# A change to a kernel

A Trainium2 kernel in raw Bass. Each change is traced through the code before it is run; then its result is given, and at the end why.

## The inputs

From the reference program:

~~~python
D_MODEL = 1024
BATCH = 1
SEQ = 512
DEPTH = 1
CHUNK = 64
N_META = 16
Q_BLOCK = 128
ATT_HEADS = 8
ATT_HEAD_DIM = 64
ATT_WIDTH = ATT_HEADS * ATT_HEAD_DIM
SSM_WIDTH = 512
SSM_GROUP = 16
SSM_GROUPS = SSM_WIDTH // SSM_GROUP
SSM_STATE = 64
N_BRANCHES = 2
IN_COLS = 3 * ATT_WIDTH + ATT_HEADS + SSM_WIDTH + N_BRANCHES * D_MODEL
SPLIT_IDX = [ATT_WIDTH, 2 * ATT_WIDTH, 3 * ATT_WIDTH, 3 * ATT_WIDTH + ATT_HEADS,
             3 * ATT_WIDTH + ATT_HEADS + SSM_WIDTH]
PEER_HEADS = 8
N_KEYS = 128
N_EXPERTS = N_KEYS * N_KEYS
PEER_TOPK = 16
KEY_DIM = 256
HALF_KEY = KEY_DIM // 2
RMS_EPS = 1e-6
NEG_INF = -1e30
kernel_name = "hybrid_fox_s5_peer_block"
~~~

The reference program's inputs, by name, type and shape:

~~~text
x: float32 [1, 512, 1024]
meta_tokens: float32 [16, 1024]
mix_norm_g: float32 [1, 1024]
w_in: float32 [1, 1024, 4104]
b_forget: float32 [1, 8]
b_gate: float32 [1, 2048]
w_att_branch: float32 [1, 512, 1024]
ssm_a_re: float32 [1, 32, 64]
ssm_a_im: float32 [1, 32, 64]
ssm_log_dt: float32 [1, 32]
ssm_b_re: float32 [1, 32, 64, 16]
ssm_b_im: float32 [1, 32, 64, 16]
ssm_c_re: float32 [1, 32, 16, 64]
ssm_c_im: float32 [1, 32, 16, 64]
ssm_d: float32 [1, 32, 16]
w_glu_val: float32 [1, 512, 1024]
w_glu_gate: float32 [1, 512, 1024]
w_out: float32 [1, 1024, 1024]
ffn_norm_g: float32 [1, 1024]
w_query: float32 [1, 1024, 2048]
sub_keys: float32 [1, 8, 2, 128, 128]
expert_u: float32 [1, 16384, 1024]
expert_v: float32 [1, 16384, 1024]
out_norm_g: float32 [1024]
~~~

## The kernel

This version passes the check below. Parts that the changes do not touch are left out, as marked.

~~~python
from contextlib import ExitStack
import math
import concourse.bass as bass
from concourse import mybir
ALU = mybir.AluOpType
ACT = mybir.ActivationFunctionType
AX = mybir.AxisListType
F32 = mybir.dt.float32
BF16 = mybir.dt.bfloat16
U32 = mybir.dt.uint32
F32R = mybir.dt.float32r
P = 128
D = 1024
DC = D // P
META = 16
SEQ = 512
L = META + SEQ
TT = SEQ // P
HEADS = 8
DH = 64
AW = HEADS * DH
AC = AW // P
SW = 512
SC = SW // P
GROUPS = 32
GCH = 16
ST = 64
NT = GROUPS * ST // P
PH = 8
HK = 2 * PH
NKEY = 128
TOPK = 16
HALF = SEQ // 2
EPS = 1e-6
NEG = -1e30
X0 = 512 - META
TWO_PI_HI = 6.28125
TWO_PI_LO = 2.0 * math.pi - 6.28125
ROUND = 1.5 * 2.0 ** 23
G_WORDS = P * HALF
RING = 8
SMALL_LOADS = 12
SLOT = 1024
O_COS, O_SIN = 0, NT * L
O_WOUT, O_SCORE = NT * L, 0
O_KT = 2 * NT * L
O_QT = O_KT + AC * L
O_MERGED = O_KT
O_VX = O_QT + AC * SEQ
O_VM = O_VX + TT * AW
O_ATT = O_VM + AW
O_WV = O_ATT + AC * SEQ
O_Z = O_WV
O_KEYS = O_Z + SC * SEQ
O_P = O_KEYS
O_PT = O_P + 2 * L
O_TOPK = O_KT
CAND = TOPK + 7 * 8 + 8
O_U = O_WV + DC * AW
O_SMALL = O_U + SC * L
TEMP = 6 * L + 2 * SEQ
def hybrid_program(nc, x, meta, g_mix, g_ffn, g_out, w_u, w_k, w_q, w_v, w_f, w_g, b_f, b_g, w_att, w_val,
                   w_gg, w_out, a_re, a_im, log_dt, b_re, b_im, c_re, c_im, d_skip, w_query, keys,
                   expert_u, expert_v, out):
    order = [("hn", i) for i in range(TT + 1)]
    order += [("u", c) for c in range(SC)] + [("B", 0), ("B", 1), ("f", 0)] + [("k", c) for c in range(AC)]
    order += [("q", c) for c in range(AC)] + [("v", i) for i in range(TT + 1)]
    alone = len(order)
    units = [(j, hp) for j in range(TT) for hp in range(AC)]
    order += [("bu_re", 0), ("bu_im", 0)]
    for i in range(NT + 1):
# ... lines 72 to 77 left out
        if i >= 1:
            order += [("gate", i - 1)]
        if i + 1 < NT:
            order += [("bu_re", i + 1), ("bu_im", i + 1)]
# ... lines 82 to 84 left out
    for c in range(DC):
        order += [("att", c), ("gg", c), ("val", c)]
    for i in range(TT + 1):
        order += ([("wout", i)] if i < TT else []) + ([("hn2", i - 1)] if i else [])
    for n in range(HK + 1):
        order += ([("qry", n)] if n < HK else []) + ([("sc", n - 1)] if n else [])
    order += [("idx", a) for a in range(3)]
    place, held, turns = {}, [0] * 4, 0
    for n, name in enumerate(order):
        if name[0] in ("bu_re", "bu_im"):
            p = 2 if name[0] == "bu_re" else 3
        elif alone <= n < together:
            p, turns = turns % 2, turns + 1
        else:
            p = n % 4
        place[name] = (p, held[p])
        held[p] += 1
    with ExitStack() as ctx:
        sb = lambda name, shape, dt=F32: ctx.enter_context(nc.sbuf_tensor(name, shape, dt))
        sem = lambda name: ctx.enter_context(nc.semaphore(name))
        gate_all = sb("gate_all", [P, G_WORDS])
        chosen = sb("chosen", [P, 3, SEQ])
        cd = sb("cd", [P, 2, NT, 32])
        iota = sb("iota", [P, P])
        zerob = sb("zerob", [P, 512], BF16)
        gmix = sb("gmix", [P, DC])
        gffn = sb("gffn", [P, DC])
        bgate = sb("bgate", [P, 2 * DC])
        dsk = sb("dsk", [P, SC])
        bfg = sb("bfg", [HEADS, 1])
        wf = sb("wf", [P, DC, HEADS])
        dskip = sb("dskip", [P, SC, 32])
        st = sb("st", [P, 64])
        with ExitStack() as mixer:
            hnT = mixer.enter_context(nc.sbuf_tensor("hnT", [P, DC, L], F32))
            ring = mixer.enter_context(nc.sbuf_tensor("ring", [P, RING, SLOT], F32))
            temp = mixer.enter_context(nc.sbuf_tensor("temp", [P, TEMP], F32))
            ident = mixer.enter_context(nc.sbuf_tensor("ident", [P, P], F32))
            identb = mixer.enter_context(nc.sbuf_tensor("identb", [P, P], BF16))
            maskb = mixer.enter_context(nc.sbuf_tensor("maskb", [P, P], BF16))
        raw = sb("raw", [P, 4, SLOT])
        h1s = sb("h1s", [P, 2, D])
        act = sb("act", [P, 2, HALF])
        wfull = sb("wfull", [P, HALF])
        hn_hi, hn_lo = sb("hn_hi", [P, DC, HALF], F32R), sb("hn_lo", [P, DC, HALF], F32R)
        u_hi, u_lo = sb("u_hi", [P, 2, SLOT], F32R), sb("u_lo", [P, SLOT], F32R)
        v_hi, v_lo = sb("v_hi", [P, SLOT], F32R), sb("v_lo", [P, SLOT], F32R)
        w_hi, w_lo = sb("w_hi", [P, 2, HALF], F32R), sb("w_lo", [P, 2, HALF], F32R)
        keys_chosen = chosen[:, 0, :].bitcast(BF16).rearrange("p (a t) -> p a t", a=2)
        numbers = chosen[:, 1, 0:HALF].bitcast(BF16).rearrange("p (e t) -> p e t", t=4)
        marks = raw[:, 3, :].bitcast(BF16).rearrange("p (a b e t) -> p a b e t", a=2, b=2, t=4)
        oh1 = raw[:, 2, :].rearrange("p (b t e) -> p b t e", b=2, t=4)
        oh2 = [v[:, b * 512:(b + 1) * 512].rearrange("p (t e) -> p t e", t=4) for v in (v_hi, v_lo) for b in range(2)]
        hn_raw = raw[:, 0:2, :].rearrange("p a (c t) -> p (a c) t", t=HALF)
        hn2_dram = nc.dram_tensor("hn2_dram", [2, P, DC * HALF], F32, kind="Internal").ap()
        h1_dram = nc.dram_tensor("h1_dram", [TT, P, D], F32, kind="Internal").ap()
        pairs = [ctx.enter_context(nc.psum_tensor(f"pair{p}", [P, 1024], F32)) for p in range(4)]
        def region(off, *shape):
            n = 1
            for s in shape:
                n *= s
            v = gate_all[:, off:off + n]
            if len(shape) == 1:
                return v
            if len(shape) == 2:
                return v.rearrange("p (a b) -> p a b", a=shape[0])
            if len(shape) == 3:
                return v.rearrange("p (a b c) -> p a b c", a=shape[0], b=shape[1])
            return v.rearrange("p (a b c d) -> p a b c d", a=shape[0], b=shape[1], c=shape[2])
        ecos, esin = region(O_COS, NT, L), region(O_SIN, NT, L)
        wout = region(O_WOUT, DC, D)
        score = region(O_SCORE, HK, TT, NKEY)
        kT, qT = region(O_KT, AC, L), region(O_QT, AC, SEQ)
        merged = region(O_MERGED, DC, SEQ)
        vx, vm = region(O_VX, TT, AW), region(O_VM, AW)
        attT, wv = region(O_ATT, AC, SEQ), region(O_WV, DC, AW)
        zT, keysT = region(O_Z, SC, SEQ), region(O_KEYS, HK, NKEY)
        prob = region(O_P, 2, L)
        probT = [region(O_PT, 5, P), ring[:, 5, 0:5 * P].rearrange("p (a b) -> p a b", a=5)]
        gates = ecos[:, :, 0:SEQ]
        uT = region(O_U, SC, L)
        fgate = region(O_ATT, 2, L)
        small = region(O_SMALL, 34, NT)
        G = region(0, P, HALF)
# ... lines 169 to 213 left out
        numbers_ready = sem("numbers_ready")
        oh1_marked, oh2_marked, oh1_ready, oh2_ready, onehot_free = (
            sem("oh1_marked"), sem("oh2_marked"), sem("oh1_ready"), sem("oh2_ready"), sem("onehot_free"))
        gmat_filled, gmat_free = sem("gmat_filled"), sem("gmat_free")
        u_product, v_product = sem("u_product"), sem("v_product")
# ... lines 219 to 247 left out
        def vacant(eng, name):
            p, k = place[name]
            if k:
                eng.wait_ge(psum_drained[p], k)
        def filled(eng, name):
            p, k = place[name]
            eng.wait_ge(psum_filled[p], k + 1)
        def drained(eng, name):
            p, k = place[name]
            eng.wait_ge(psum_drained[p], k + 1)
# ... lines 258 to 267 left out
        NW = 5
        wslot = {(a, b): (n % NW, 16 * (n // NW + 1)) for n, (a, b, _) in enumerate(wloads)}
        def weights(name):
            return ring[:, wslot[name][0], :].rearrange("p (k m) -> p k m", m=P)
        NLOAD = 15
        block = ctx.enter_context(nc.Block())
        @block.sync
        def _(sp):
# ... lines 276 to 285 left out
            def load_w(n):
                a, b, src = wloads[n]
                s = n % NW
                if n >= NW:
                    filled(sp, wloads[n - NW][:2])
                size = src.shape[1]
                sp.dma_start(ring[:, s, 0:size], src).then_inc(ring_landed[s], 16)
# ... lines 293 to 325 left out
            for hf in range(2):
# ... lines 327 to 331 left out
                def load_u(s, row, n):
                    sp.wait_ge(u_split, n + 1)
                    sp.dma_start(raw[:, s, :], expert_u[row].rearrange("a p n -> p (a n)")).then_inc(u_landed[s], 16)
                def load_v(s, row, n):
                    sp.wait_ge(v_split, n + 1)
                    sp.dma_start(raw[:, 2 + s, :], expert_v[row].rearrange("a p n -> p (a n)")).then_inc(v_landed[s], 16)
                for s in range(2):
                    load_u(s, slice(s, s + 1), half + s)
                sp.wait_ge(onehot_free, 4 + (hf + 1) * (HALF // 4))
                for s in range(2):
                    load_v(s, slice(s, s + 1), half + s)
# ... lines 343 to 352 left out
        def _(pool):
            steps = [0]
            def chain(ins):
                steps[0] += 1
                ins.then_inc(pool_step, 1)
                pool.wait_ge(pool_step, steps[0])
# ... lines 359 to 363 left out
            chain(pool.affine_select(out=maskb[:], in_=maskb[:], compare_op=ALU.is_ge, fill=NEG, base=0,
                                     pattern=[[-1, P]], channel_multiplier=1))
            chain(pool.iota(iota[:], [[1, P]], base=0, channel_multiplier=0, allow_small_or_imprecise_dtypes=True))
            chain(pool.memset(zerob[:], 0.0))
            pool.memset(cd[:], 0.0).then_inc(consts_ready, 1)
            pool.memset(ecos[:, :, 0:1], 1.0)
# ... lines 370 to 375 left out
            while n < L:
# ... lines 377 to 380 left out
                for a in range(0, NT, per):
                    b = a + per
                    tmp = ptmp[:, 0:per * m].rearrange("p (a b) -> p a b", a=per)
                    bc = cn[:, a:b].unsqueeze(2).to_broadcast([P, per, m])
                    bs = sn[:, a:b].unsqueeze(2).to_broadcast([P, per, m])
                    src_c, src_s = ecos[:, a:b, 0:m], esin[:, a:b, 0:m]
                    dst_c, dst_s = ecos[:, a:b, n:n + m], esin[:, a:b, n:n + m]
# ... lines 388 to 416 left out
            for h in range(PH + 1):
                if h >= 1:
                    pool.wait_ge(eighths_ready, h)
                    e, r = partf[:, 0], partf[:, 1]
                    pool.tensor_scalar(is9, e, float(CAND // 8 - 1), None, ALU.is_equal)
                    pool.tensor_scalar(row8, e, -1.0, 0.0, ALU.add, ALU.max)
                    chain(pool.tensor_scalar(is1, e, 1.0, 8.0, ALU.is_equal, ALU.mult))
                    chain(pool.tensor_tensor(is9, is9, r, ALU.mult))
                    flat = lambda v: v.rearrange("p i k -> p (i k)")
# ... lines 426 to 428 left out
                if h < PH:
                    pool.wait_ge(lists_ready, h + 1)
                    a, b, c = topv[:, 2 * h], topv[:, 2 * h + 1], cand[h % 2]
                    pool.tensor_tensor(c[:, :, 0:TOPK], a[:, :, 0:1].to_broadcast([P, TT, TOPK]), b, ALU.add)
                    pool.tensor_tensor(c[:, :, TOPK:CAND - 8].rearrange("p i (a b) -> p i a b", a=7),
                                       a[:, :, 1:8].unsqueeze(3).to_broadcast([P, TT, 7, 8]),
                                       b[:, :, 0:8].unsqueeze(2).to_broadcast([P, TT, 7, 8]), ALU.add)
                    pool.tensor_tensor(c[:, :, CAND - 8:CAND], a[:, :, 8:16], b[:, :, 0:1].to_broadcast([P, TT, 8]),
                                       ALU.add).then_inc(cand_ready, 1)
                if h >= 1:
                    for a in range(2 if h < PH else 1):
                        k = 2 * (h - 1) + a
                        pool.wait_ge(places_ready, k + 1)
                        index = topf[:, k].rearrange("p i w -> p w i").unsqueeze(3).to_broadcast([P, TOPK, TT, TOPK])
                        by_tile = pick[a].rearrange("p w (i k) -> p w i k", i=TT)
                        chain(pool.tensor_tensor(by_tile, by_tile, index, ALU.mult))
                        chain(pool.tensor_tensor(pick[a][:, 0:8], pick[a][:, 0:8], pick[a][:, 8:16], ALU.add))
                        pool.tensor_tensor(pick[a][:, 0:4], pick[a][:, 0:4], pick[a][:, 4:8], ALU.add).then_inc(pick_done, 1)
            for p in range(3):
                drained(pool, ("idx", p))
            def gate_rows(hf):
                with pool.Fori(0, HALF // 16) as it:
                    for b in range(4):
                        g = it * 4 + b + hf * (HALF // 4)
                        pool.wait_ge(oh1_marked, g + 1)
                        pool.wait_ge(onehot_free, g + 3)
                        gate = chosen[:, 2, bass.ds(it * 16 + b * 4 + hf * HALF, 4)].unsqueeze(2).to_broadcast([P, 4, P])
                        pool.tensor_tensor(oh1[:, b % 2], marks[:, 0, b % 2].rearrange("p e t -> p t e"), gate, ALU.mult)\
                            .then_inc(oh1_ready, 1)
            pool.sem_inc(oh1_ready, 2)
            gate_rows(0)
            pool.wait_ge(h1_stored, 16 * TT)
            for hf in range(2):
                if hf:
                    pool.wait_ge(out_stored, 2 * 16)
                for i in range(2):
                    pool.dma_start(h1s[:, i], h1_dram[hf * 2 + i]).then_inc(h1_landed[i], 16)
                if hf == 0:
                    gate_rows(1)
                for i in range(2):
                    pool.wait_ge(out_ready, hf * 2 + i + 1)
                    pool.dma_start(out[(hf * 2 + i) * P:(hf * 2 + i + 1) * P, :], h1s[:, i]).then_inc(out_stored, 16)
            pool.wait_ge(out_stored, 16 * TT)
        @block.tensor
        def _(pe):
            pe.wait_ge(consts_ready, 1)
            def transposes(name, i, src, rows):
                vacant(pe, name)
                for c in range(DC):
                    mm = pe.transpose(pair(name)[:, c * P:c * P + rows], src[0:rows, c * P:(c + 1) * P], ident[0:rows, 0:rows])
                mm.then_inc(full_sem(name), 1)
            for i in range(TT + 1):
                pe.wait_ge(hn_ready, i + 1)
# ... lines 482 to 485 left out
            def project(name, rhs, kc, cols):
                vacant(pe, name)
                s, v = wslot[name]
                pe.wait_ge(ring_landed[s], v)
                w = weights(name)
                for (dst, lo, hi) in cols:
                    for c in range(kc):
                        mm = pe.matmul(pair(name)[:, dst:dst + hi - lo], w[:, c, :], rhs[:, c, lo:hi],
                                       start=(c == 0), stop=(c == kc - 1))
                mm.then_inc(full_sem(name), 1)
            both = [(X0, 0, META), (512, META, L)]
            for c in range(SC):
                project(("u", c), hnT, DC, both)
            pe.wait_ge(bd_ready, 1)
            for a in range(2):
                vacant(pe, ("B", a))
                for q in range(4):
                    mm = pe.transpose(pair(("B", a))[:, q * P:(q + 1) * P],
                                      bd[:, a, 4 * q:4 * q + 4, :].rearrange("p a b -> p (a b)"), ident[:])
                mm.then_inc(full_sem(("B", a)), 1)
            pe.wait_ge(loaded, 16 * SMALL_LOADS)
            vacant(pe, ("f", 0))
            for dst, lo, hi in both:
                for c in range(DC):
                    mm = pe.matmul(pair(("f", 0))[0:HEADS, dst:dst + hi - lo], wf[:, c, :], hnT[:, c, lo:hi],
                                   start=(c == 0), stop=(c == DC - 1))
            mm.then_inc(full_sem(("f", 0)), 1)
            for c in range(AC):
                project(("k", c), hnT, DC, both)
# ... lines 515 to 517 left out
            for i in range(TT + 1):
                vacant(pe, ("v", i))
                lo, n = (0, META) if i == 0 else (META + (i - 1) * P, P)
                for c in range(DC):
                    mm = pe.matmul(pair(("v", i))[0:n, 0:AW], hnT[:, c, lo:lo + n], wv[:, c, :],
                                   start=(c == 0), stop=(c == DC - 1))
                mm.then_inc(full_sem(("v", i)), 1)
            for a in range(2):
                drained(pe, ("B", a))
            for c in range(SC):
                drained(pe, ("u", c))
            pe.wait_ge(dskip_ready, 1)
            def b_times_u(i):
                q = 32 * (i % 4)
                for a, kind in enumerate(("bu_re", "bu_im")):
                    name = (kind, i)
                    vacant(pe, name)
                    for dst, lo, hi in both:
                        mm = pe.matmul(pair(name)[:, dst:dst + hi - lo], bT[q:q + 32, a, i // 4, :],
                                       uT[q:q + 32, i // 4, lo:hi], start=True, stop=True)
                    mm.then_inc(full_sem(name), 1)
            def c_times_x(i):
                name = ("y", i)
                vacant(pe, name)
                q = 32 * (i % 4)
                y = pair(name)[q:q + 32, 0:SEQ]
                pe.matmul(y, dskip[q:q + 32, i // 4, :], uT[q:q + 32, i // 4, META:L], start=True, stop=False)
                pe.wait_ge(state_ready, i + 1)
                pe.matmul(y, cd[:, 0, i, :], xs[0], start=False, stop=False)
                pe.matmul(y, cd[:, 1, i, :], xs[1], start=False, stop=True).then_inc(full_sem(name), 1)
            def logits(j, hp):
                keys_x = (j + 1) * P
                for h in (2 * hp, 2 * hp + 1):
# ... lines 551 to 555 left out
                    S = pair(name)
                    pe.matmul(S[:, X0:512], q, kT[b:b + 64, hp, 0:META], start=True, stop=False)
                    pe.matmul(S[:, X0:512], eh, ncum[:, 0:META], start=False, stop=True)
                    pe.matmul(S[:, 512:512 + keys_x], q, kT[b:b + 64, hp, META:META + keys_x], start=True, stop=False)
                    pe.matmul(S[:, 512:512 + keys_x], eh, ncum[:, META:META + keys_x], start=False, stop=False)
                    pe.matmul(S[:, 512 + keys_x - P:512 + keys_x], identb[:], maskb[:], start=False, stop=True)\
                      .then_inc(full_sem(name), 1)
            def times_v(j, hp):
                for h in (2 * hp, 2 * hp + 1):
# ... lines 565 to 568 left out
                    for s in range(j + 1):
                        mm = pe.transpose(pair(name)[:, s * P:(s + 1) * P],
                                          prob[:, h % 2, META + s * P:META + (s + 1) * P], ident[:])
                    mm.then_inc(full_sem(name), 1)
                o = ("O", j, hp)
                vacant(pe, o)
                for h in (2 * hp, 2 * hp + 1):
# ... lines 576 to 578 left out
                    O = pair(o)[b:b + 64, 0:P]
                    pe.matmul(O, vm[0:META, h * DH:(h + 1) * DH], pT[0:META, 4, :], start=True, stop=False)
                    for s in range(j + 1):
                        mm = pe.matmul(O, vx[:, s, h * DH:(h + 1) * DH], pT[:, s, :], start=False, stop=(s == j))
                mm.then_inc(full_sem(o), 1)
            pe.wait_ge(ncum_ready, 1)
            for c in range(AC):
# ... lines 586 to 592 left out
            for i in range(NT + 1):
# ... lines 594 to 597 left out
                if i >= 1:
                    project(("gate", i - 1), hnT, DC, x_cols)
                if i + 1 < NT:
                    b_times_u(i + 1)
                if i >= 1:
                    c_times_x(i - 1)
            for hp in range(AC):
                drained(pe, ("O", TT - 1, hp))
            pe.wait_ge(z_ready, SC)
            for c in range(DC):
                project(("att", c), attT, AC, t_cols)
                project(("gg", c), zT, SC, t_cols)
                project(("val", c), zT, SC, t_cols)
            pe.wait_ge(wout_landed, 16)
            pe.wait_ge(merged_ready, DC)
            for i in range(TT + 1):
                if i < TT:
                    name = ("wout", i)
                    vacant(pe, name)
                    for hf in range(2):
                        for c in range(DC):
                            mm = pe.matmul(pair(name)[:, hf * 512:(hf + 1) * 512], merged[:, c, i * P:(i + 1) * P],
                                           wout[:, c, hf * 512:(hf + 1) * 512], start=(c == 0), stop=(c == DC - 1))
                    mm.then_inc(full_sem(name), 1)
                if i >= 1:
                    pe.wait_ge(hn_ready, TT + 1 + i)
# ... lines 624 to 628 left out
            for n in range(HK + 1):
                if n < HK:
                    project(("qry", n), hnT, DC, t_cols)
                if n >= 1:
                    name = ("sc", n - 1)
                    vacant(pe, name)
                    drained(pe, ("qry", n - 1))
                    o = ((n - 1) % 2) * 512
                    for i in range(TT):
                        mm = pe.matmul(pair(name)[:, i * P:(i + 1) * P], temp[:, o + i * P:o + (i + 1) * P],
                                       keysT[:, n - 1, :], start=True, stop=True)
                    mm.then_inc(full_sem(name), 1)
            pe.sem_inc(onehot_free, 4)
            pe.sem_inc(u_product, 2)
            pe.sem_inc(v_product, 2)
            pe.wait_ge(chosen_ready, 1)
            for a in range(3):
                name = ("idx", a)
                vacant(pe, name)
                for i in range(TT):
                    mm = pe.transpose(pair(name)[:, i * P:(i + 1) * P],
                                      picked[:, a, i].rearrange("p h k -> p (h k)"), ident[:])
                mm.then_inc(full_sem(name), 1)
            for p in range(4):
                pe.wait_ge(psum_drained[p], held[p])
            def open_and_close(start):
                for p in range(2):
                    for b in range(2):
                        mm = pe.matmul(pairs[p][:, b * 512:(b + 1) * 512], zerob[:, 0:P], zerob[:], start=start,
                                       stop=not start, skip_group_check=True)
                return mm
            for hf in range(2):
                half = hf * P
                def u_part(s, n):
                    pe.wait_ge(u_hi_ready, n + half + 1)
                    out_a = pairs[2 + s][:, 0:HALF]
                    for c in range(DC):
                        for k, b in enumerate((hn_hi, hn_lo)):
                            pe.matmul(out_a, u_hi[:, s, c * P:(c + 1) * P], b[:, c, :], start=(c == 0 and k == 0), stop=False)
                    pe.wait_ge(u_split, n + half + 3)
                    for c in range(DC):
                        mm = pe.matmul(out_a, u_lo[:, c * P:(c + 1) * P], hn_hi[:, c, :], start=False, stop=(c == DC - 1))
                    mm.then_inc(u_product, 1)
                def v_part(s, n):
                    pe.wait_ge(v_hi_ready, (n + half) * 2 + 2)
                    pe.wait_ge(w_ready, n + half + 2)
                    for w, v in ((w_hi, v_hi), (w_lo, v_hi), (w_hi, v_lo)):
                        if v is v_lo:
                            pe.wait_ge(v_split, n + half + 3)
                        for i in range(2):
                            for b in range(2):
                                mm = pe.matmul(pairs[i][:, b * 512:(b + 1) * 512], w[:, s, i * P:(i + 1) * P],
                                               v[:, b * 512:(b + 1) * 512], start=False, stop=False,
                                               skip_group_check=True)
                    mm.then_inc(v_product, 1)
                with pe.Fori(0, HALF // 16) as it:
                    for s in range(4):
                        g = it * 4 + s + hf * (HALF // 4)
                        pe.wait_ge(gmat_free, g + 1)
                        pe.wait_ge(oh2_ready, g + 3)
                        pe.wait_ge(oh1_ready, g + 3)
                        for t in range(4):
                            mm = pe.matmul(pairs[2 + s // 2][:, (s % 2) * 512 + t * P:(s % 2) * 512 + (t + 1) * P],
                                           oh2[s][:, t].bitcast(F32), oh1[:, s % 2, t], start=True, stop=True)
                        mm.then_inc(onehot_free, 1)
                pe.wait_ge(gmat_free, 4 + (hf + 1) * HALF // 4)
                u_part(0, 0)
                if hf:
                    pe.wait_ge(h2_ready, 2)
                open_and_close(True)
                with pe.Fori(0, P // 2 - 1) as it:
                    for s in range(2):
                        n = it * 2 + s
                        pe.wait_ge(gelu_done, n + half + 1)
                        u_part(1 - s, n + 1)
                        v_part(s, n)
                pe.wait_ge(gelu_done, P - 2 + half + 1)
                u_part(1, P - 1)
                v_part(0, P - 2)
                v_part(1, P - 1)
                open_and_close(False).then_inc(acc_ready, 1)
        @block.scalar
        def _(ac):
            def final(g):
                ac.wait_ge(h2_ready, g + 1)
                ac.activation(act[:].rearrange("p s t -> p (s t)").bitcast(BF16), h1s[:, g % 2], ACT.Square,
                              accum_out=st[:, 9 + g:10 + g]).then_inc(squared, 1)
                ac.wait_ge(squared, g + 1)
                ac.activation(st[:, 25 + g:26 + g], st[:, 9 + g:10 + g], ACT.Sqrt, bias=epsc,
                              scale=1.0 / D).then_inc(root_ready, 1)
            def rms(tile, src, rows, junk):
                ac.activation(junk, src, ACT.Square, accum_out=st[0:rows, tile:tile + 1]).then_inc(act_step, 1)
                steps[0] += 1
                ac.wait_ge(act_step, steps[0])
                ac.activation(st[0:rows, 16 + tile:17 + tile], st[0:rows, tile:tile + 1], ACT.Sqrt,
                              bias=epsc[0:rows, :], scale=1.0 / D).then_inc(root_ready, 1)
# ... lines 725 to 737 left out
            def evac(name, dst, cols, scale=1.0, rows=P):
                filled(ac, name)
                ac.activation(dst, pair(name)[0:rows, cols[0]:cols[1]], ACT.Copy, scale=scale).then_inc(free_sem(name), 1)
            for c in range(SC):
                evac(("u", c), uT[:, c, :], (X0, X0 + L))
            ac.wait_ge(bd_ready, 1)
# ... lines 744 to 757 left out
            for i in range(NT + 1):
                if i >= 1:
                    j, hp = units[i - 1]
                    for h in (2 * hp, 2 * hp + 1):
                        name = ("PT", j, h)
                        filled(ac, name)
                        if i >= 2:
                            filled(ac, ("O",) + units[i - 2])
                        ac.activation(probT[h % 2][0:META, 4, :], pair(name)[0:META, 4 * P:5 * P], ACT.Copy)
                        ac.activation(probT[h % 2][:, 0:j + 1, :].rearrange("p a b -> p (a b)"),
                                      pair(name)[:, 0:(j + 1) * P], ACT.Copy).then_inc(free_sem(name), 1)
                    evac(("O", j, hp), attT[:, hp, j * P:(j + 1) * P], (0, P))
                if i < NT:
# ... lines 771 to 779 left out
                if i >= 1:
                    ac.wait_ge(state_ready, i)
                    evac(("gate", i - 1), gates[:, i - 1, :], (0, SEQ))
                    name, q, c = ("y", i - 1), 32 * ((i - 1) % 4), (i - 1) // 4
                    filled(ac, name)
                    ac.activation(zT[q:q + 32, c, :], pair(name)[q:q + 32, 0:SEQ], ACT.Copy).then_inc(free_sem(name), 1)
            for i in range(NT - 4, NT):
                drained(ac, ("y", i))
            for c in range(SC):
                ac.activation(zT[:, c, :], zT[:, c, :], ACT.Gelu).then_inc(z_ready, 1)
            drained(ac, ("gate", 2 * DC - 1))
            drained(ac, ("gate", 2 * DC - 2))
            for c in range(DC):
                for n in (c, DC + c):
# ... lines 794 to 820 left out
            ac.sem_inc(gmat_free, 4)
            ac.sem_inc(oh2_ready, 2)
            ac.sem_inc(gelu_done, 1)
            ac.sem_inc(w_full, 2)
            for hf in range(2):
                if hf:
                    ac.wait_ge(u_product, P + 2)
                ac.wait_ge(hn2_landed, 16 * (hf + 1))
                ac.activation(hn_hi[:], hn_raw, ACT.Copy).then_inc(hn2_hi, 1)
                half = hf * P
                def round_u(s, n, k):
                    ac.wait_ge(u_landed[s], k * 16 + hf * P * 8)
                    ac.wait_ge(u_product, n + half + 1)
                    ac.activation(u_hi[:, s, :], raw[:, s, :], ACT.Copy).then_inc(u_hi_ready, 1)
                def round_v(s, n, k):
                    ac.wait_ge(v_landed[s], k * 16 + hf * P * 8)
                    ac.wait_ge(v_product, n + half + 2)
                    for b in range(2):
                        ac.activation(v_hi[:, b * 512:(b + 1) * 512], raw[:, 2 + s, b * 512:(b + 1) * 512],
                                      ACT.Copy).then_inc(v_hi_ready, 1)
                def gelu(s, n):
                    ac.wait_ge(u_product, n + half + 3)
                    ac.wait_ge(w_full, n + half + 1)
                    ac.activation(act[:, s, :], pairs[2 + s][:, 0:HALF], ACT.Gelu).then_inc(gelu_done, 1)
                for s in range(2):
                    round_u(s, s, 1)
                if hf == 0:
                    ac.activation(numbers, iota[:].unsqueeze(2).to_broadcast([P, P, 4]), ACT.Copy).then_inc(numbers_ready, 1)
                    for a in range(2):
                        evac(("idx", a), keys_chosen[:, a, :], (0, SEQ))
                    evac(("idx", 2), chosen[:, 2, :], (0, SEQ))
                else:
                    ac.wait_ge(w_ready, P + 1)
                def widen(g, b):
                    ac.wait_ge(oh2_marked, g + 1 + hf * (HALF // 4))
                    ac.wait_ge(onehot_free, g + 1 + hf * (HALF // 4))
                    ac.activation(oh2[b], marks[:, 1, b % 2].rearrange("p e t -> p t e"), ACT.Copy).then_inc(oh2_ready, 1)
                def read_gates(g, b, place):
                    ac.wait_ge(onehot_free, g + 5 + hf * (HALF // 4))
                    ac.activation(G[:, :, place],
                                  pairs[2 + b // 2][:, (b % 2) * 512:(b % 2 + 1) * 512].rearrange("p (t e) -> p e t", t=4),
                                  ACT.Copy).then_inc(gmat_free, 1)
                widen(0, 0)
                widen(1, 1)
                with ac.Fori(0, HALF // 16 - 1) as it:
                    for b in range(4):
                        widen(it * 4 + b + 2, (b + 2) % 4)
                        read_gates(it * 4 + b, b, bass.ds(it * 16 + b * 4, 4))
                for b in range(4):
                    g = HALF // 4 - 4 + b
                    if b < 2:
                        widen(g + 2, b + 2)
                    read_gates(g, b, slice(4 * g, 4 * g + 4))
                if hf:
                    final(0)
                    final(1)
                with ac.Fori(0, P // 2 - 1) as it:
                    for s in range(2):
                        m = it * 2 + s
                        gelu(s, m)
                        round_u(s, m + 2, it + 2)
# ... lines 882 to 888 left out
        def _(dve):
            steps = [0]
            def chain(ins):
                steps[0] += 1
                ins.then_inc(dve_step, 1)
                dve.wait_ge(dve_step, steps[0])
            def mul(out, a, b):
                return dve.tensor_tensor(out, a, b, ALU.mult)
# ... lines 897 to 899 left out
            def normalise(tile, src, dst, rows):
                dve.wait_ge(root_ready, tile + 1)
                chain(dve.reciprocal(st[0:rows, 32 + tile:33 + tile], st[0:rows, 16 + tile:17 + tile]))
                dve.tensor_scalar(dst, src, st[0:rows, 32 + tile:33 + tile], None, ALU.mult).then_inc(hn_ready, 1)
            def to_features(name, dst, rows, gain):
                filled(dve, name)
                mul(dst, pair(name).rearrange("p (c t) -> p c t", c=DC)[:, :, 0:rows],
                    gain[:, :].unsqueeze(2).to_broadcast([P, DC, rows])).then_inc(free_sem(name), 1)
            dve.wait_ge(gmix_landed, 16)
            for i in range(TT + 2):
# ... lines 910 to 918 left out
            S = lambda k: small[:, k, :]
# ... lines 920 to 948 left out
            chain(mul(ci, ci, rden))
            crb = cr.unsqueeze(2).to_broadcast([P, NT, GCH])
            cib = ci.unsqueeze(2).to_broadcast([P, NT, GCH])
            for a, (p, q, op) in enumerate((((crb, 0), (cib, 1), ALU.subtract), ((crb, 1), (cib, 0), ALU.add))):
                mul(bprod[:, 0], braw[:, p[1]], p[0])
# ... lines 954 to 1002 left out
            for i, (j, hp) in enumerate(units):
                n = META + (j + 1) * P
                for h in (2 * hp, 2 * hp + 1):
                    name = ("S", j, h)
                    filled(dve, name)
                    dve.tensor_reduce(negmax[:, h % 2:h % 2 + 1], pair(name)[:, X0:X0 + n], AX.X, ALU.max,
                                      negate=True).then_inc(rowmax_ready, 1)
                recur(i)
                for h in (2 * hp, 2 * hp + 1):
# ... lines 1012 to 1054 left out
            def sum_picks(h, lists=2):
                for a in range(lists):
                    dve.wait_ge(pick_done, 2 * h + a + 1)
                    chain(dve.tensor_reduce(picked[:, a, :, h, :],
                                            pick[a][:, 0:4].rearrange("p w (i k) -> p i k w", i=TT), AX.X, ALU.add))
            chain(dve.tensor_copy(which, iota[:, 0:TOPK].unsqueeze(2).to_broadcast([P, TOPK, TT * TOPK])))
            def key_lists(n):
                drained(dve, ("sc", n))
                chain(top16([(topv[:, n, i, :], topi[:, n, i, :], score[:, n, i, :], work[:, i]) for i in range(TT)]))
            for h in range(PH + 1):
# ... lines 1065 to 1080 left out
                if g >= 0:
                    dve.wait_ge(split_ready, g + 1)
                    for a in range(2):
                        dve.tensor_tensor(pick[a], place_ab[:, a].unsqueeze(1).to_broadcast([P, TOPK, TT * TOPK]), which,
                                          ALU.is_equal).then_inc(places_ready, 1)
            dve.tensor_tensor(gexp, best, best[:, :, :, 0:1].to_broadcast([P, PH, TT, TOPK]), ALU.subtract)\
               .then_inc(gates_raw, 1)
            dve.sem_inc(u_split, 2)
            dve.sem_inc(v_split, 2)
            dve.sem_inc(w_ready, 1)
            def split_tokens(hf):
                dve.wait_ge(hn2_hi, hf + 1)
                dve.tensor_tensor(hn_lo[:], hn_raw, hn_hi[:].bitcast(F32), ALU.subtract).then_inc(hn2_split, 1)
            dve.wait_ge(places_ready, HK)
            by_tile = pick[1].rearrange("p w (i k) -> p w i k", i=TT)
            chain(mul(by_tile, by_tile,
                      topf[:, HK - 1].rearrange("p i w -> p w i").unsqueeze(3).to_broadcast([P, TOPK, TT, TOPK])))
            chain(dve.tensor_reduce(picked[:, 1, :, PH - 1, :], pick[1].rearrange("p w (i k) -> p i k w", i=TT), AX.X, ALU.add))
            split_tokens(0)
# ... lines 1100 to 1103 left out
            chain(dve.reciprocal(norm, norm))
            chain(mul(gflat, gflat, norm.unsqueeze(2).to_broadcast([P, PH * TT, TOPK])))
            dve.tensor_copy(picked[:, 2], gexp.rearrange("p h i k -> p i h k")).then_inc(chosen_ready, 1)
            for a in range(3):
                drained(dve, ("idx", a))
            def add_residual(g):
                dve.wait_ge(h1_landed[g % 2], 16 * (g // 2 + 1))
                dve.wait_ge(acc_ready, g // 2 + 1)
                h = h1s[:, g % 2]
                dve.tensor_tensor(h, h, pairs[g % 2][:, :], ALU.add).then_inc(h2_ready, 1)
            def final(g):
                h = h1s[:, g % 2]
                dve.wait_ge(root_ready, 10 + g)
                chain(dve.reciprocal(st[:, 41 + g:42 + g], st[:, 25 + g:26 + g]))
                dve.scalar_tensor_tensor(out=h, in0=h, scalar=st[:, 41 + g:42 + g], in1=gout, op0=ALU.mult,
                                         op1=ALU.mult).then_inc(out_ready, 1)
            dve.wait_ge(numbers_ready, 1)
            dve.wait_ge(gout_landed, 16)
            dve.wait_ge(hn2_stored, 32)
            dve.wait_ge(h1_stored, 16 * TT)
            for hf in range(2):
                half = hf * P
                def split_u(s, n):
                    dve.wait_ge(u_hi_ready, n + half + 1)
                    dve.wait_ge(u_product, n + half + 2)
                    dve.tensor_tensor(u_lo[:], raw[:, s, :], u_hi[:, s, :].bitcast(F32), ALU.subtract).then_inc(u_split, 1)
                if hf:
                    split_tokens(1)
                    dve.wait_ge(v_product, P + 2)
                with dve.Fori(0, HALF // 16) as it:
                    for b in range(4):
                        g = it * 4 + b + hf * (HALF // 4)
                        for a, used, ready in ((0, oh1_ready, oh1_marked), (1, oh2_ready, oh2_marked)):
                            dve.wait_ge(used, g + 1)
                            key = keys_chosen[:, a, bass.ds(it * 16 + b * 4 + hf * HALF, 4)].unsqueeze(1)
                            dve.tensor_tensor(marks[:, a, b % 2], numbers, key.to_broadcast([P, P, 4]), ALU.is_equal)\
                               .then_inc(ready, 1)
                split_u(0, 0)
                if hf:
                    add_residual(0)
                    add_residual(1)
                    final(0)
                    final(1)
                dve.wait_ge(gmat_free, 4 + (hf + 1) * HALF // 4)
                def split_v(s, n):
                    for b in range(2):
                        c = slice(b * 512, (b + 1) * 512)
                        dve.wait_ge(v_hi_ready, (n + half) * 2 + 1 + b)
                        ins = dve.tensor_tensor(v_lo[:, c], raw[:, 2 + s, c], v_hi[:, c].bitcast(F32), ALU.subtract)
                    ins.then_inc(v_split, 1)
                def weigh(s, n, row):
                    dve.wait_ge(gelu_done, n + half + 2)
                    dve.wait_ge(w_ready, n + half + 1)
                    dve.tensor_tensor(wfull[:], act[:, s, :], G[:, row, :].rearrange("p a t -> p (a t)"), ALU.mult)\
                       .then_inc(w_full, 1)
                    dve.wait_ge(w_full, n + half + 3)
                    dve.wait_ge(v_product, n + half + 1)
                    dve.tensor_copy(w_hi[:, s, :], wfull[:]).then_inc(w_rounded, 1)
                    dve.wait_ge(w_rounded, n + half + 1)
                    dve.tensor_tensor(w_lo[:, s, :], wfull[:], w_hi[:, s, :].bitcast(F32), ALU.subtract).then_inc(w_ready, 1)
                with dve.Fori(0, P // 2 - 1) as it:
                    for s in range(2):
# ... lines 1166 to 1178 left out
def kernel(**inputs):
# ... lines 1180 to 1183 left out
    def chunks(w):
        k, n = w.shape
        return w.reshape(k // P, P, n // P, P).transpose(2, 1, 0, 3).reshape(n // P, P, k)
    def rows(w):
        return w.reshape(w.shape[0] // P, P, -1).transpose(1, 0, 2)
    def states(w):
        return np.moveaxis(w.reshape((NT, 2 * ST) + w.shape[2:]), 1, 0)
# ... lines 1191 to 1193 left out
    data = {
# ... lines 1195 to 1205 left out
        "c_re": states(a["ssm_c_re"][0].transpose(0, 2, 1)), "c_im": states(a["ssm_c_im"][0].transpose(0, 2, 1)),
        "d_skip": a["ssm_d"].reshape(SC, P).T,
        "w_query": chunks(a["w_query"][0]),
        "keys": a["sub_keys"][0].reshape(HK, NKEY, P).transpose(2, 0, 1),
# ... lines 1210 to 1214 left out
    for name, v in data.items():
        v = np.ascontiguousarray(v)
        arrays[f"in_{name}"] = v
        args.append(nc.dram_tensor(f"in_{name}", v.shape, mybir.dt.from_np(v.dtype), kind="ExternalInput").ap())
    args.append(nc.dram_tensor("out", (SEQ, D), F32, kind="ExternalOutput").ap())
# ... lines 1220 to 1223 left out
~~~

## The check

Each version is built for the chip and then run in the instruction-level simulator with its race detector on. The run must end, and the outputs must be finite and agree with the reference within bounds. A version can fail by a data race, a semaphore race, a deadlock, NaN or inf, wrong values, a read of memory that it has not written, or a refusal by the build. The simulator fills memory that was never written with NaN and refuses most reads of bytes that still belong to an earlier tile.

## Change 1, to the kernel above

~~~diff
--- before.py
+++ after.py
@@ -106,14 +106,13 @@
         chosen = sb("chosen", [P, 3, SEQ])
         cd = sb("cd", [P, 2, NT, 32])
         iota = sb("iota", [P, P])
-        zerob = sb("zerob", [P, 512], BF16)
+        zerob = sb("zerob", [P, P], BF16)
         gmix = sb("gmix", [P, DC])
         gffn = sb("gffn", [P, DC])
         bgate = sb("bgate", [P, 2 * DC])
         dsk = sb("dsk", [P, SC])
         bfg = sb("bfg", [HEADS, 1])
         wf = sb("wf", [P, DC, HEADS])
-        dskip = sb("dskip", [P, SC, 32])
         st = sb("st", [P, 64])
         with ExitStack() as mixer:
             hnT = mixer.enter_context(nc.sbuf_tensor("hnT", [P, DC, L], F32))
@@ -121,6 +120,7 @@
             temp = mixer.enter_context(nc.sbuf_tensor("temp", [P, TEMP], F32))
             ident = mixer.enter_context(nc.sbuf_tensor("ident", [P, P], F32))
             identb = mixer.enter_context(nc.sbuf_tensor("identb", [P, P], BF16))
+            dskip = mixer.enter_context(nc.sbuf_tensor("dskip", [P, SC, 32], F32))
             maskb = mixer.enter_context(nc.sbuf_tensor("maskb", [P, P], BF16))
         raw = sb("raw", [P, 4, SLOT])
         h1s = sb("h1s", [P, 2, D])
@@ -129,11 +129,13 @@
         hn_hi, hn_lo = sb("hn_hi", [P, DC, HALF], F32R), sb("hn_lo", [P, DC, HALF], F32R)
         u_hi, u_lo = sb("u_hi", [P, 2, SLOT], F32R), sb("u_lo", [P, SLOT], F32R)
         v_hi, v_lo = sb("v_hi", [P, SLOT], F32R), sb("v_lo", [P, SLOT], F32R)
+        marks_more = sb("marks_more", [P, HALF])
         w_hi, w_lo = sb("w_hi", [P, 2, HALF], F32R), sb("w_lo", [P, 2, HALF], F32R)
         keys_chosen = chosen[:, 0, :].bitcast(BF16).rearrange("p (a t) -> p a t", a=2)
         numbers = chosen[:, 1, 0:HALF].bitcast(BF16).rearrange("p (e t) -> p e t", t=4)
-        marks = raw[:, 3, :].bitcast(BF16).rearrange("p (a b e t) -> p a b e t", a=2, b=2, t=4)
-        oh1 = raw[:, 2, :].rearrange("p (b t e) -> p b t e", b=2, t=4)
+        marks = [[v.bitcast(BF16).rearrange("p (e t) -> p e t", t=4) for v in pair_of]
+                 for pair_of in ((wfull[:], marks_more[:]), (act[:, 0], act[:, 1]))]
+        oh1 = raw[:, 2:4, :].rearrange("p s (b t e) -> p (s b) t e", b=2, t=4)
         oh2 = [v[:, b * 512:(b + 1) * 512].rearrange("p (t e) -> p t e", t=4) for v in (v_hi, v_lo) for b in range(2)]
         hn_raw = raw[:, 0:2, :].rearrange("p a (c t) -> p (a c) t", t=HALF)
         hn2_dram = nc.dram_tensor("hn2_dram", [2, P, DC * HALF], F32, kind="Internal").ap()
@@ -451,9 +453,9 @@
                     for b in range(4):
                         g = it * 4 + b + hf * (HALF // 4)
                         pool.wait_ge(oh1_marked, g + 1)
-                        pool.wait_ge(onehot_free, g + 3)
+                        pool.wait_ge(onehot_free, g + 1)
                         gate = chosen[:, 2, bass.ds(it * 16 + b * 4 + hf * HALF, 4)].unsqueeze(2).to_broadcast([P, 4, P])
-                        pool.tensor_tensor(oh1[:, b % 2], marks[:, 0, b % 2].rearrange("p e t -> p t e"), gate, ALU.mult)\
+                        pool.tensor_tensor(oh1[:, b], marks[0][b % 2].rearrange("p e t -> p t e"), gate, ALU.mult)\
                             .then_inc(oh1_ready, 1)
             pool.sem_inc(oh1_ready, 2)
             gate_rows(0)
@@ -653,8 +655,8 @@
                 pe.wait_ge(psum_drained[p], held[p])
             def open_and_close(start):
                 for p in range(2):
-                    for b in range(2):
-                        mm = pe.matmul(pairs[p][:, b * 512:(b + 1) * 512], zerob[:, 0:P], zerob[:], start=start,
+                    for b in range(8):
+                        mm = pe.matmul(pairs[p][:, b * P:(b + 1) * P], zerob[:], zerob[:], start=start,
                                        stop=not start, skip_group_check=True)
                 return mm
             for hf in range(2):
@@ -689,7 +691,7 @@
                         pe.wait_ge(oh1_ready, g + 3)
                         for t in range(4):
                             mm = pe.matmul(pairs[2 + s // 2][:, (s % 2) * 512 + t * P:(s % 2) * 512 + (t + 1) * P],
-                                           oh2[s][:, t].bitcast(F32), oh1[:, s % 2, t], start=True, stop=True)
+                                           oh2[s][:, t].bitcast(F32), oh1[:, s, t], start=True, stop=True)
                         mm.then_inc(onehot_free, 1)
                 pe.wait_ge(gmat_free, 4 + (hf + 1) * HALF // 4)
                 u_part(0, 0)
@@ -854,7 +856,7 @@
                 def widen(g, b):
                     ac.wait_ge(oh2_marked, g + 1 + hf * (HALF // 4))
                     ac.wait_ge(onehot_free, g + 1 + hf * (HALF // 4))
-                    ac.activation(oh2[b], marks[:, 1, b % 2].rearrange("p e t -> p t e"), ACT.Copy).then_inc(oh2_ready, 1)
+                    ac.activation(oh2[b], marks[1][b % 2].rearrange("p e t -> p t e"), ACT.Copy).then_inc(oh2_ready, 1)
                 def read_gates(g, b, place):
                     ac.wait_ge(onehot_free, g + 5 + hf * (HALF // 4))
                     ac.activation(G[:, :, place],
@@ -1136,7 +1138,7 @@
                         for a, used, ready in ((0, oh1_ready, oh1_marked), (1, oh2_ready, oh2_marked)):
                             dve.wait_ge(used, g + 1)
                             key = keys_chosen[:, a, bass.ds(it * 16 + b * 4 + hf * HALF, 4)].unsqueeze(1)
-                            dve.tensor_tensor(marks[:, a, b % 2], numbers, key.to_broadcast([P, P, 4]), ALU.is_equal)\
+                            dve.tensor_tensor(marks[a][b % 2], numbers, key.to_broadcast([P, P, 4]), ALU.is_equal)\
                                .then_inc(ready, 1)
                 split_u(0, 0)
                 if hf:
~~~

### Trace

1. Hunks in order.
 - `zerob` shrinks from [P,512] to [P,P] bf16, 1024 to 256 bytes.
 - `dskip` (512 bytes) moves into the mixer scope between `identb` and `maskb`.
 - `marks_more` (1024 bytes) is added before `w_hi`.
 - `marks` becomes four views: `wfull`, `marks_more`, `act[:,0]`, `act[:,1]`. `oh1` becomes four slots over `raw[:,2:4]`.
 - Pool: the wait on `onehot_free` falls from g+3 to g+1, with output slot `b`.
 - PE: `open_and_close` issues eight 128-column matmuls per pair, and the gate matmul reads `oh1[:, s, t]`.
 - ACT `widen` and the DVE marker use the new views.

2. Space, in bytes per partition. The fixed named part is now 131072+6144+4096+512+256+32+32+64+16+4+256+256 = 142740. The mixer is 16896+32768+16768+512+256+512+256 = 67968. The tail is 16384+8192+2048+1024+16384+12288+8192+1024+4096 = 69632. The larger overlay gives 212372, against 212992 (208 KiB). Before, it was 144020+68608 = 212628. Small alignment pads are of the same kind on both sides, so the peak falls by about 256. It fits.

3. Overlay addresses from the mixer base: hnT 0–16896, ring 16896–49664, temp 49664–66432, ident to 66944, identb to 67200, dskip to 67712, maskb to 67968. Tail: raw 0–16384, act 24576–26624, wfull to 27648, v_hi and v_lo 56320–64512, marks_more 64512–65536, w_hi to 67584, w_lo to 69632. Does an early writer destroy `dskip`? Only `w_hi` and `w_lo` cover it, first written in `weigh`. PE's `c_times_x` reads it behind `dskip_ready` and finished long before. Its writer is in left-out lines, but it kept its name. Closed.

4. Is DVE's first mark write ordered after the last mixer users? `act` and `wfull` lie in ring slots 1 and 2, which hold query weights. PE reads those in `project(("qry", n))` before the idx transposes, and DVE runs `drained(dve, ("idx", a))` for all three. `marks_more` is temp words 3712–3968. DVE additionally waits `hn2_stored` 32, `h1_stored` 16*TT and `numbers_ready`. Exact users of that temp piece are partly left out. The printed late reader of temp, `sc`, uses words 0–1023 and precedes idx. Query projection, scoring and pool picking all feed `chosen_ready` and so idx. No printed access is left open.

5. Pool now writes `raw[:,3]`, which DVE wrote before. In the first half those bytes are hnT. Pool waits `oh1_marked` ≥ 1 first, and DVE increments that only after the waits in step 4. Closed by `pool.wait_ge(oh1_marked, g + 1)`.

6. Shapes. `raw[:,2:4,:]` with b=2, t=4 gives e=128; strides 1024 for s and 512 for b merge into one axis of four, so `oh1` is [P,4,4,128]. Slot b of `oh1` is 512 words. Each mark view is 256 fp32 = 512 bf16 = [P,128,4], which fits `numbers` and the broadcast key. All operands are in SBUF and start at partition 0. Legal for Pool, DVE and ACT.

7. Does the loosened wait overwrite a slot in use? PE does `pe.sem_inc(onehot_free, 4)`, then one increment per group. At g=0..3 pool waits for 1..4: free at once, into slots 0..3. At g=4 it waits for 5: group 0 is complete, and slot 0 was its slot. At g=63 it waits for 64: groups 0..59 are complete, and slot 3 was last used by 59. The second half starts at g=64, waiting for 65 → group 60, slot 0. PE reads `oh1[:, s]` with s = g mod 4, after `oh1_ready` ≥ g+3, which with the preload of 2 means multiply g is done. Closed.

8. Do mark pairs get reused too soon? DVE waits `used` ≥ g+1 on each of `oh1_ready` and `oh2_ready`, both preloaded with 2. At g=0 and 1 it passes. At g=2 it needs 3, so read 0 is done and view 0 is free. At g=63 it needs 64, so reads through 61 are done. Each reader waits its `*_marked` count g+1. Closed.

9. Now `act` and `wfull` are shared with the expert loop. In the first half, can ACT's first `gelu` overwrite a mark still being read? `gelu` follows all `widen` and `read_gates` calls in ACT's queue. The last `read_gates` waits `onehot_free` 68, which needs the last group, which needs the last `oh2_ready`. So the last read is complete. `weigh` writes `wfull` after `dve.wait_ge(gmat_free, 4 + (hf + 1) * HALF // 4)`, hence after every group and every pool multiply. Closed.

10. Turn of the half: DVE marks write `act`, `wfull`, and pool writes `raw[:,2:4]`. DVE first waits `v_product` P+2 = 130: preload 2 plus 128 products. Each product waited `w_ready` n+2, so every `weigh` has finished reading `act` and `wfull`, and each waited `v_split`, so `raw[:,2:4]` has been read by DVE. ACT's reads of it preceded, through `v_hi_ready`. Pool inherits this through `oh1_marked` ≥ 65.

11. Does `final` on ACT, whose junk output is all of `act`, collide with second-half marks? It stands after the last `read_gates` and waits `h2_ready`, which `add_residual` raises after DVE's mark loop. The last `widen` is known complete by `onehot_free`. The junk is not read back. DVE's later `wfull` write sits behind `gmat_free` again. Closed.

12. SP's expert-v loads into `raw[:,2:4]`: `sp.wait_ge(onehot_free, 4 + (hf + 1) * (HALF // 4))` is 68 or 132, so every group has consumed all four slots, the new third and fourth included. Closed.

13. PSUM opening: four `start=True` matmuls now fall in one 2 KiB bank. The Trainium skill's PSUM page says a first matmul clears written-bits, not data, over the whole bank by quadrants written. After b=0..3 the data of all 512 columns is zero, but bits are set only for columns 384–511. Does the accumulation go wrong? The first `v_part` matmul has `start=False` and covers all 512 columns: columns 0–383 are overwritten with the product and their bits set, columns 384–511 are added onto 0. Both are right, and later products add. All 128 partitions are written, so no quadrant is partial. Second half: `pe.wait_ge(h2_ready, 2)` keeps the reopening behind both reads.

14. Closing: eight `start=False` matmuls per pair add zeros where bits are set by then; nothing changes. Each stays within one bank, and `skip_group_check=True` covers them all. `acc_ready` hangs on the last, and matmuls complete in program order. `zerob` is [128,128] as both operands, filled by `pool.memset(zerob[:], 0.0)` with a `chain` before `consts_ready`.

15. Cycle check: pool's wait only became weaker. DVE marks need pool and ACT from two groups back, PE needs both, and ACT frees `gmat_free`. At start the preloads 2, 2, 4, 4 let group 0 through. No cycle.

16. Nothing printed fails. The riskiest new access is the DVE mark write into `act` and `wfull` at the start of the second half, closed by `dve.wait_ge(v_product, P + 2)`. The remaining doubt is an unseen late use of the temp tail or of `zerob` beyond 128 columns. The forecast is a pass.

Verdict before the run: it passes the check (chance of passing: 90 in 100).

### Result

The version passed the check.

## Why change 1 passed

A near version was refused by the build:

~~~text
AssertionError: ran out of SBUF while allocating tensor w_lo (dt.float32r[128, 2, 256]); need 2048B, have 1952B (base=227392, top=229344)
  line 1222, in kernel: hybrid_program(nc, *args)
  line 133, in hybrid_program: w_hi, w_lo = sb("w_hi", [P, 2, HALF], F32R), sb("w_lo", [P, 2, HALF], F32R)
  line 103, in <lambda>: sb = lambda name, shape, dt=F32: ctx.enter_context(nc.sbuf_tensor(name, shape, dt))
~~~

From that version to this one:

~~~diff
--- before.py
+++ after.py
@@ -114,5 +114,4 @@
         bfg = sb("bfg", [HEADS, 1])
         wf = sb("wf", [P, DC, HEADS])
-        dskip = sb("dskip", [P, SC, 32])
         st = sb("st", [P, 64])
         with ExitStack() as mixer:
@@ -122,4 +121,5 @@
             ident = mixer.enter_context(nc.sbuf_tensor("ident", [P, P], F32))
             identb = mixer.enter_context(nc.sbuf_tensor("identb", [P, P], BF16))
+            dskip = mixer.enter_context(nc.sbuf_tensor("dskip", [P, SC, 32], F32))
             maskb = mixer.enter_context(nc.sbuf_tensor("maskb", [P, P], BF16))
         raw = sb("raw", [P, 4, SLOT])
~~~

The change was closest to breaking on SBUF space. The message for the near version puts `w_lo` at base 227392 with top 229344: 1952 bytes free and 2048 needed, so 96 short. The near version keeps `dskip = sb("dskip", [P, SC, 32])` among the tensors that stay for the whole program. This version allocates it with `mixer.enter_context(nc.sbuf_tensor("dskip", [P, SC, 32], F32))`, in the scope that closes before `raw`. That lowers every tail tensor by 4*32*4 = 512 bytes, so `w_lo` ends at about 228928, leaving 416. The rule, that the named tensors must end below top, comes from the message.

The mixer grows to 67968 bytes, less than the 69632-byte tail, so the move costs nothing at the peak. The tail reuses the bytes of `dskip`, but only `w_hi` and `w_lo` cover them. `weigh` writes those after the last `c_times_x`.

The other edits hold through counts. Four `oh1` slots match `pool.wait_ge(onehot_free, g + 1)` with `pe.sem_inc(onehot_free, 4)`. Marks in `act` and `wfull` wait at the turn on `dve.wait_ge(v_product, P + 2)`. By the PSUM page, the eight opening matmuls per pair zero all the data and leave some bits clear, so the first full product overwrites or adds onto zero.

On a chip. No chip run of this version is shown, and a pass in the simulator leaves that open.

The trace in hindsight. The forecast was right. Steps 2 and 3 decide the space and the reuse of `dskip`; steps 7 to 13 close the ordering and PSUM risks.

Step 2 is false in its limit, "against 212992 (208 KiB)". The near version's sum by the same count is 212372 + 512 = 212884, which that limit would accept with 108 to spare, yet the build refused it by 96. In this unpadded count the limit is 212788, so the margin is 416, not 620. The conclusion that this version fits stands.

Step 4 rested partly on left-out users of `temp`, and step 3 on the left-out writer of `dskip`. The pass settles, for the simulator, the doubt about late `temp` users and about `zerob` beyond 128 columns.

To carry over. When a change adds a lasting SBUF tensor to a nearly full kernel, add up the bytes of each overlay and do not trust a nominal 208 KiB limit to the last few hundred bytes; a tensor moved into a scope that closes early needs its last reader placed before the writers that reuse its bytes.
